# A change to a kernel

A Trainium2 kernel in raw Bass. Each change is traced through the code before it is run; then its result is given, and at the end why.

## The inputs

From the reference program:

~~~python
D_MODEL = 1024
BATCH = 1
SEQ = 512
DEPTH = 2
DA_HEADS = 4
DA_QK = 64
DA_V = 2 * DA_QK
DA_WIDTH = DA_HEADS * DA_V
ROPE_DIM = DA_QK // 4
ROPE_THETA = 500000.0
Q_BLOCK = 128
SC_WIDTH = 256
SC_CONV = 3
S5_WIDTH = 256
S5_GROUP = 16
S5_GROUPS = S5_WIDTH // S5_GROUP
S5_STATE = 64
M2_HEADS = 4
M2_HEAD_DIM = 64
M2_WIDTH = M2_HEADS * M2_HEAD_DIM
M2_GROUPS = 2
M2_STATE = 128
M2_CONV = 4
M2_CHUNK = 128
M2_XBC = M2_WIDTH + 2 * M2_GROUPS * M2_STATE
D_MIX = DA_WIDTH + SC_WIDTH + S5_WIDTH + M2_WIDTH
OFF_Q = 0
OFF_K = OFF_Q + DA_WIDTH
OFF_V = OFF_K + DA_WIDTH
OFF_SC = OFF_V + DA_WIDTH
OFF_S5 = OFF_SC + 3 * SC_WIDTH
OFF_M2Z = OFF_S5 + S5_WIDTH
OFF_M2XBC = OFF_M2Z + M2_WIDTH
OFF_M2DT = OFF_M2XBC + M2_XBC
D_PROJ = OFF_M2DT + M2_HEADS
D_FF = 2816
FFN_CONV = 3
EPS = 1e-6
kernel_name = "hybrid_parallel_heads_diffattn_shortconv_s5_ssd"
~~~

The reference program's inputs, by name, type and shape:

~~~text
x: float32 [1, 512, 1024]
ln1_g: float32 [2, 1024]
w_in: float32 [2, 1024, 3588]
qk_norm_g: float32 [2, 2, 64]
da_lambda: float32 [2, 4, 64]
subln_g: float32 [2, 128]
sc_conv_w: float32 [2, 3, 256]
s5_lam_re: float32 [2, 16, 64]
s5_lam_im: float32 [2, 16, 64]
s5_log_dt: float32 [2, 16]
s5_b_re: float32 [2, 16, 64, 16]
s5_b_im: float32 [2, 16, 64, 16]
s5_c_re: float32 [2, 16, 16, 64]
s5_c_im: float32 [2, 16, 16, 64]
s5_d: float32 [2, 256]
s5_w_glu: float32 [2, 256, 256]
s5_b_glu: float32 [2, 256]
m2_conv_w: float32 [2, 4, 768]
m2_conv_b: float32 [2, 768]
m2_dt_bias: float32 [2, 4]
m2_a_log: float32 [2, 4]
m2_d: float32 [2, 4]
m2_norm_g: float32 [2, 256]
w_out: float32 [2, 1280, 1024]
ln2_g: float32 [2, 1024]
ffn_w_gate: float32 [2, 1024, 2816]
ffn_w_up: float32 [2, 1024, 2816]
ffn_conv_w: float32 [2, 3, 2816]
ffn_w_down: float32 [2, 2816, 1024]
~~~

## The kernel

This version passes the check below. Parts that the changes do not touch are left out, as marked.

~~~python
from contextlib import ExitStack
import numpy as np
import concourse.bass as bass
from concourse import mybir
F32 = mybir.dt.float32
F32R = mybir.dt.float32r
BF16 = mybir.dt.bfloat16
ALU = mybir.AluOpType
ACT = mybir.ActivationFunctionType
AX = mybir.AxisListType.X
L = 2
D, T, P = 1024, 512, 128
KD = D // P
NQ = T // P
HEADS, QK = 4, 64
ROPE = 16
ROT0, ROT1 = QK - ROPE, QK + ROPE
THETA = 500000.0
SJ, SH = 8, 32
M2H, M2P = 4, 64
FF, FHALF = 22, 11
MIXC, MIXA, MIXB, MIXD = 0, 2, 6, 8
MIXED = 10
KLATE, KEARLY = MIXB, MIXED - MIXB
STEPS = HEADS * NQ
CH, NC = 4, T // 4
BLOCKS = 3
# ... lines 28 to 34 stand in the diff
GATES = 3
V_BANK = [0, 1, 6, 7]
HEAD_BANK = [0, 0, 2, 6]
WHOLE_MEAN = 5
EPS = 1e-6
NIN = 28
FINE, COARSE = 32, 16
NT = FINE + COARSE
NEG = -1e30
INV2PI = float(np.float32(1 / (2 * np.pi)))
ROUND = float(1.5 * 2**23)
C1 = 6.28125
C2 = float(np.float32(np.round((2 * np.pi - C1) * 2**21) / 2**21))
C3 = float(np.float32(2 * np.pi - C1 - C2))
PI_CAP = 3.1415925
CONSTS, _o = {}, 0
for _name, _n in [("ident", P), ("ones", P), ("tri", P), ("block", P), ("cap", P), ("pick", 4)]:
    CONSTS[_name] = slice(_o, _o + _n)
# ... lines 53 to 62 left out
for _name, _n in [("dal", 4 * QK), ("linit", 1), ("mask", P)]:
    PRE[_name] = slice(_o, _o + _n)
# ... lines 65 to 67 left out
def build(nc, A):
    with ExitStack() as ctx:
# ... lines 70 to 86 left out
        mh = sb("mh", [P, FHALF, T], F32R)
        ml = sb("ml", [P, FHALF, T], F32R)
        raw = sb("raw", [P, 2, FHALF * P])
        wh = sb("wh", [P, 2, FHALF * P], F32R)
        wl = sb("wl", [P, 2, FHALF * P], F32R)
# ... lines 92 to 96 left out
        sq_high, sq_low = [sb(f"sqk_{n}", [P, T], F32R, at=offsets["v"] + (2 + i) * T * 4) for i, n in enumerate(("high", "low"))]
# ... lines 98 to 102 left out
        sA, sB, sC, sD = [sb(f"s5{n}", [P, T], at=offsets["mh"] + i * T * 4) for i, n in enumerate("abcd")]
        powered = sb("s5_powered", [P, 2, SJ, CH, SH], at=offsets["mh"] + 4 * T * 4)
        y_turned = sb("s5_y", [P, 2, T], at=offsets["mh"] + 4 * T * 4)
        u_chunks = sb("s5_chunks", [P, SJ, NC], at=offsets["ml"] + 4 * T * 4)
        c_state = [sb(f"s5_states{i}", [P, SJ, CH, SH], at=offsets[n] + MIXD * T * 4) for i, n in enumerate(("ml", "mh"))]
        kernels = sb("s5_kernels", [P, 2, 2 * CH - 1, SH], at=offsets["mh"])
        product = sb("s5_product", [P, SJ, CH, SH], at=offsets["mh"] + 2 * T * 4)
        b_chunk = [sb(f"s5_inputs{n}", [P, BLOCKS, P], at=offsets[t] + (p * FHALF * P + KD * P) * 4)
                   for n, (t, p) in enumerate((t, p) for t in ("raw", "wh", "wl") for p in range(2))]
        sE, rotc, rots, s5t = [sb(f"s5{n}", [P, T], at=offsets["ml"] + i * T * 4) for i, n in enumerate("efgh")]
        ex = [sb(f"ex{i}", [P, T], at=offsets[n] + (FHALF - 1) * T * 4) for i, n in enumerate(("mh", "ml"))]
# ... lines 114 to 116 left out
        pre_end = [offsets["ml"] + MIXB * T * 4]
# ... lines 118 to 124 left out
        assert pre_end[0] <= offsets["ml"] + MIXD * T * 4
        pre_end[0] = offsets["ml"] + MIXD * T * 4
# ... lines 127 to 141 left out
        local = [sb(f"s5_local{i}", [P, 4, P], at=offsets["mh"] + (4 + i) * T * 4) for i in range(2)]
# ... lines 143 to 158 left out
        raw2 = sb("raw2", [P, FHALF * P], at=offsets["wglu"])
        raws = [raw[:, 0, :], raw[:, 1, :], raw2[:, :]]
        t_at = [offsets["qk"] + i * 3 * HT * 4 for i in range(2 * KW - 1)] + [offsets["G"] + 4 * T * 4]
        t_his = [sb(f"t_high{k}", [P, 3 * HT], F32R, at=t_at[KW + k]) for k in range(KW)]
        t_los = [sb(f"t_low{k}", [P, 3 * HT], F32R, at=t_at[k]) for k in range(KW)]
# ... lines 164 to 169 left out
        bank = [ctx.enter_context(nc.psum_tensor(f"bank{b}", [P, T], F32)) for b in range(8)]
# ... lines 171 to 180 left out
        unit_done, unit_out, resid = sem("unit_done"), sem("unit_out"), sem("resid")
        raw_full = [sem(f"raw_full{p}") for p in range(3)]
        pair_high, pair_low, pair_sub, pair_sum, pair_step, pair_read = [
            sem(n) for n in ("pair_high", "pair_low", "pair_sub", "pair_sum", "pair_step", "pair_read")]
        t_ready, t_high, t_low = sem("t_ready"), sem("t_high"), sem("t_low")
        wh_full, wh_free, wl_full = sem("wh_full"), sem("wh_free"), sem("wl_full")
# ... lines 187 to 222 left out
        g_ready, g_silu, h_ready, h_high, hid_ready = [
            sem(n) for n in ("g_ready", "g_silu", "h_ready", "h_high", "hid_ready")]
        def counter():
            at = {}
            def nth(s, k=1):
                at[s.num] = at.get(s.num, 0) + k
                return at[s.num]
# ... lines 230 to 238 left out
        def unit_out_of(l, s):
            return l * (NIN - NQ + 4 * FHALF) + s + 1
        def par_of(l, name, i=0, n=1):
            return par_all[:, l, PARAMS[name][0] + i:PARAMS[name][0] + i + n]
        G_FIRST, G_IN, G_OE, G_OL, G_GU, G_DN = (A["w_first"], KD * P), (A["w_in"], KD * P), \
            (A["w_oe"], KEARLY * P), (A["w_ol"], KLATE * P), \
            (A["w_gu"], KD * P), (A["w_dn"], FHALF * P)
        UNITS, UNIT_AT, PAIRS_AT = [], [], {}
        for _l in range(L):
            _first = len(UNITS)
            UNITS += [(G_FIRST, _l, i) for i in range(2)] + [(G_IN, _l, i) for i in range(NIN - 2)]
            UNITS += [(G_OE, _l, i) for i in range(8)] + [(G_OL, _l, i) for i in range(8)]
            for _h in range(2):
                UNITS += [(G_GU, _l, _h * 2 * FHALF + i) for i in range(2 * FHALF)]
                if (_l, _h) in PAIRED:
                    PAIRS_AT[len(UNITS)] = (_l, _h)
                else:
                    UNITS += [(G_DN, _l, _h * 8 + i) for i in range(8)]
            UNIT_AT += [(_l, i) for i in range(len(UNITS) - _first)]
        COLS = [group[1] for group, _, _ in UNITS]
        LAYER_AT = [UNIT_AT.index((_l, 0)) for _l in range(L)]
        STAGE = {_n: _st for _st, _n in enumerate(PAIRS_AT)}
        RAW, PAIR_RAW, _loads = [], [], [0, 0, 0]
        _turn = 0
        for _n in range(len(UNITS) + 1):
# ... lines 264 to 269 left out
            if _n < len(UNITS):
                _loads[(_n + _turn) % 2] += 1
                RAW.append(((_n + _turn) % 2, _loads[(_n + _turn) % 2]))
        def pair_of(n):
            if n - 1 in STAGE:
                return 4 * STAGE[n - 1] + 3
            return 4 * STAGE[n] + 3 if n in STAGE else None
# ... lines 277 to 280 left out
        def _(sp):
            def weights(g):
                (src, cols), l, i = UNITS[g]
                if g in STAGE:
                    sp.wait_ge(pair_sub, PAIR_SUBS * pair_of(g))
                elif g - 1 in STAGE:
                    sp.wait_ge(pair_sub, PAIR_SUBS * (pair_of(g) + 1))
                elif g >= 2:
                    sp.wait_ge(wl_full, g - 1)
                s = UNIT_AT[g][1] - 4
                if 16 <= s < 24:
                    sp.wait_ge(unit_out, unit_out_of(l, s))
                    for to, of in ((0, 1), (1, 0)):
                        sp.dma_start(partner[s % 2][ROT0 + to:ROT1:2, :],
                                     G[ROT0 + of:ROT1:2, s % 2, :]).then_inc(partner_in[s % 2], 16)
                r = RAW[g][0]
                sp.dma_start(raws[r][:, 0:cols], src[l, i]).then_inc(raw_full[r], 16)
            def pair_weights(n):
                l, half = PAIRS_AT[n]
                for i in range(KD):
                    j = 4 * STAGE[n] + (i - 3) // 2
                    if 1 <= i <= 2:
                        sp.wait_ge(wl_full, n - 2 + i)
                    elif i >= 3 and (i - 3) % 2 == 0:
                        sp.wait_ge(pair_sum, PAIR_SUMS * (j + 1))
                    elif i >= 3:
                        sp.wait_ge(pair_sub, PAIR_SUBS * (j + 1))
                    r = PAIR_RAW[KD * STAGE[n] + i][0]
                    sp.dma_start(raws[r], A["w_dn"][l, half * KD + i]).then_inc(raw_full[r], 16)
            sp.dma_start(rates[:, :], A["rates"]).then_inc(rates_loaded, 16)
            sp.dma_start(par_all[:, :, :], A["par"]).then_inc(par_loaded, 16)
            for i in range(KD):
                sp.dma_start(x[:, i, :], A["x"][:, i, :]).then_inc(x_loaded[i], 16)
# ... lines 314 to 316 left out
            sp.dma_start(cst[:, :], A["cst"]).then_inc(cst_loaded, 16)
            sp.dma_start(pre[:, :, :], A["pre"]).then_inc(pre_loaded, 16)
            for g in range(2, len(UNITS)):
# ... lines 320 to 323 left out
                if s == 2:
                    if l:
                        sp.wait_ge(glu_full, 2 * l)
                    sp.dma_start(bmat[:, :, :, :], A["bmat"][l]).then_inc(mats_full, 16)
                    sp.dma_start(wglu[:, :, :], A["wglu"][l]).then_inc(mats_full, 16)
                if g == 2:
                    sp.dma_start(rotary[:, :, :], A["rotary"]).then_inc(late_loaded, 16)
                    sp.dma_start(cmat[:, :, :, :], A["cmat"]).then_inc(late_loaded, 16)
                if 11 <= s <= 14:
                    i = (s - 11) // 2
                    if s % 2:
                        sp.wait_ge(unit_out, unit_out_of(l, 8 + i))
                    for r in range(2 * (s - 11) % 4, 2 * (s - 11) % 4 + 2):
                        for j in range(4):
                            sp.dma_start(u_chunks[SH * r:SH * r + SH, 4 * i + j, :],
                                         u[SH * j:SH * j + SH, i, (CH - 1 - r) * NC:(CH - r) * NC]).then_inc(chunked[i], 16)
                if s in (20, 21, 26, 27):
                    i = (s - 20) // 6
                    if s in (20, 26):
                        sp.wait_ge(y_copied, 2 * l + i + 1)
                    for t in range(2 * ((s - 20) % 6), 2 * ((s - 20) % 6) + 2):
                        for j in range(4):
                            sp.dma_start(y_turned[SH * j:SH * j + SH, i, t * NC:(t + 1) * NC],
# ... lines 347 to 353 stand in the diff
        def _(pool):
            nth = counter()
            own, owned = chain(pool_own)
            tt = nc.gpsimd.tensor_tensor
            unit = iter(range(len(UNITS)))
            temp_free = []
            def low():
                g = next(unit)
                p, cols = g % 2, COLS[g]
# ... lines 363 to 369 stand in the diff
                   ALU.subtract).then_inc(wl_full, 1)
            def pair_lows(n):
# ... lines 372 to 385 stand in the diff
            def after(i):
                own(i)
                pool.wait_ge(pool_own, owned())
            def table(l, i, c):
                if i == c == 0:
                    pool.wait_ge(unit_out, unit_out_of(l, 0))
                shape, js = [P, 4, COARSE, FINE // CH], slice(4 * i, 4 * i + 4)
                coarse = [rot[:, l, k, js, FINE:NT].unsqueeze(3).broadcast_to(shape) for k in range(2)]
                fine = [rot[:, l, k, js, 0:FINE:CH].unsqueeze(2).broadcast_to(shape) for k in range(2)]
                out, t = [k[:, :].rearrange("p (j a b) -> p j a b", j=4, a=COARSE) for k in (tab[i][c], s5t)]
                own(tt(out, coarse[c], fine[0], ALU.mult))
                after(tt(t, coarse[1 - c], fine[1], ALU.mult))
                w = tt(tab[i][c][:, :], tab[i][c][:, :], s5t[:, :], ALU.add if c else ALU.subtract)
                if c:
                    w.then_inc(tab_full, 1)
                    pool.wait_ge(tab_full, 2 * l + i + 1)
# ... lines 402 to 451 left out
            for l in range(L):
# ... lines 453 to 480 left out
                for half in range(2):
                    for _ in range(2 * FHALF):
                        low()
                    if (l, half) in PAIRED:
                        pair_lows(UNIT_AT.index((l, NIN + 16 + 2 * FHALF)) if half == 0 else len(UNITS))
# ... lines 486 to 489 left out
        def _(pe):
            mm = nc.tensor.matmul
# ... lines 492 to 494 left out
            number = iter(range(len(UNITS)))
# ... lines 496 to 501 left out
            def unit(b, K, hi, lo, out, ready=None, within=None, each=None):
# ... lines 503 to 508 left out
                for part, ks in enumerate(parts):
                    for k in ks:
# ... lines 511 to 514 left out
                        mm(bank[b][:, :], wh[:, p, k * P:(k + 1) * P], lo[:, k, :], start=(k == 0), stop=False)
                        if ready is not None:
                            w = mm(bank[b][:, :], wh[:, p, k * P:(k + 1) * P], hi[:, k, :], start=False, stop=False)
                    if ready is None:
                        for k in ks:
                            w = mm(bank[b][:, :], wh[:, p, k * P:(k + 1) * P], hi[:, k, :], start=False, stop=False)
# ... lines 521 to 526 left out
                    for k in ks:
                        w = mm(bank[b][:, :], wl[:, p, k * P:(k + 1) * P], hi[:, k, :], start=False, stop=(k == K - 1))
                w.then_inc(unit_done, 1)
            def units(n, K, hi, lo, out, ready=None, first=0, banks=2):
                for i in range(first, first + n):
                    unit(i % banks, K, hi, lo, out, ready if i == 0 else None)
            def pairs(n):
                for j in range(4 * STAGE[n], 4 * STAGE[n] + 4):
                    first = j % 4 == 0
                    r, q, v2, s = PAIR_BANKS[j % 2]
                    high, low, sub, step, read = [k * j for k in (PAIR_HIGHS, PAIR_LOWS, PAIR_SUBS, PAIR_STEPS, PAIR_READS)]
                    k1, k2 = slice(0, KW), slice(KW, 2 * KW)
                    ta, tb = slice(0, HT), slice(HT, T)
                    def claim_pair(b, read_at):
                        if b in free_at:
                            pe.wait_ge(*free_at[b])
                        free_at[b] = (pair_read, read + read_at)
                    def moving(name, part):
                        if name == "x":
                            return [(mh, ml)[part][:, k, ta] for k in range(KW)]
                        if name == "t1":
                            return [(mh, ml)[part][:, k, tb] for k in range(KW)]
                        if name == "b21":
                            return [(mh, ml)[part][:, KW + k, ta] for k in range(KW)]
                        if name == "b22":
                            return [(mh, ml)[part][:, KW + k, tb] for k in range(KW)]
                        t = ("t2", "t3", "t4").index(name)
                        return [(t_his, t_los)[part][k][:, t * HT:(t + 1) * HT] for k in range(KW)]
                    def run(out, w, at, name, part, start=False, stop=False):
                        for k, b in enumerate(moving(name, part)):
                            i = mm(out, w[:, at[0], at[1] + k * P:at[1] + (k + 1) * P], b, start=start and k == 0,
                                   stop=stop and k == KW - 1, skip_group_check=True)
                        return i
                    def high_passes(out, at, name, start):
                        run(out, wh, at, name, 1, start=start)
                        return run(out, wh, at, name, 0)
                    def low_pass(out, at, name):
                        return run(out, wl, at, name, 0, stop=True)
                    def last_tile(out, p, cols, start):
                        at = slice(2 * WB, FHALF * P)
# ... lines 567 to 580 stand in the diff
                    pe.wait_ge(pair_low, low + 2)
                    low_pass(bank[q][:, ta], (0, WB), "b21").then_inc(pair_step, 1)
# ... lines 583 to 589 stand in the diff
                    high_passes(bank_s, (1, 0), "t1", True).then_inc(pair_step, 1)
                    pe.wait_ge(pair_sub, sub + 1)
# ... lines 592 to 614 stand in the diff
                    pe.wait_ge(ones_ready, 1)
                    claim(7, act_free[7])
                pe.wait_ge(sq_full, nth(sq_full))
                w = mm(bank[7][:, :], ones0[:, :], G[:, k % 2, :], start=(k == 0), stop=(k == KD - 1))
                w.then_inc(*((sq_summed, 1) if k < KD - 1 else (act_bank[7], 1)))
            def rms_sum():
                nth(sq_full, KD)
                pe.wait_ge(sq_free, nth(sq_free, KD))
                claim(7, act_free[7])
                mm(bank[7][:, :], ones, ssum[:, :], start=True, stop=True).then_inc(act_bank[7], 1)
            def dt_rows():
                pe.wait_ge(wdt_ready, nth(wdt_ready))
                claim(5, dve_free[5])
                for k in range(KD):
                    r = SH * (k % 4)
                    w = mm(bank[5][r:r + SH, :], wdt[:, k, :], x[:, k, :], start=(k < 4), stop=(k >= 4))
                w.then_inc(dve_bank[5], 1)
            def dt_turn():
                pe.wait_ge(dve_free[5], raised(dve_free[5], 0))
                claim(5, dve_free[5])
                for t in range(NQ):
                    w = mm(bank[5][:, t * M2H:(t + 1) * M2H], G[:, 5, t * P:(t + 1) * P], pick, start=True, stop=True)
# ... lines 637 to 645 left out
            def s5_kernels(l):
                pe.wait_ge(cf_ready, nth(cf_ready))
                claim(6, kernels_copied)
                for i in range(2):
                    for c in range(2):
                        for j in range(4):
                            w = mm(bank[6][SH * j:SH * j + SH, i * P:(i + 1) * P], cf[:, c, 4 * i + j, :],
# ... lines 653 to 661 left out
            def s5_in(l, i):
# ... lines 663 to 666 left out
                for c in range(2):
                    for j in range(4):
                        k = c * SJ + 4 * i + j
                        w = mm(bank[2 + c][:, j * NC:(j + 1) * NC], b_chunk[k // BLOCKS][:, k % BLOCKS, :],
                               u_chunks[:, 4 * i + j, :], start=True, stop=True)
                    w.then_inc(dve_bank[2 + c], 1)
            def s5_out(l, i):
# ... lines 674 to 676 left out
                for j in range(4):
                    mm(bank[y][:, j * NC:(j + 1) * NC], local[i][:, j, :], u_chunks[:, 4 * i + j, :], start=(j == 0), stop=False)
                pe.wait_ge(states_ready, 2 * (l + 1))
                for c, (state, ready, read) in enumerate(((sE, s5x_ready, s5x_read), (s5im, s5im_ready, s5_summed))):
                    pe.wait_ge(ready, nth(ready))
                    for j in range(4):
                        w = mm(bank[y][:, j * NC + 1:(j + 1) * NC], c_state[c][:, 4 * i + j].rearrange("p a b -> p (a b)"),
                               state[:, j * NC:(j + 1) * NC - 1], start=False, stop=(c == 1 and j == 3))
                    w.then_inc(read, 1)
            def s5_glu():
                pe.wait_ge(gelu_done, nth(gelu_done, 2))
                for i in range(2):
                    claim(i, glu_full)
                    for k in range(2):
                        w = mm(bank[i][:, :], wglu[:, k, i * P:(i + 1) * P], u[:, k, :], start=(k == 0), stop=(k == 1))
                    w.then_inc(act_bank[i], 1)
            def m2_sums():
                pe.wait_ge(adt_ready, nth(adt_ready))
                claim(7, dve_free[7])
                mm(bank[7][:, 0:16], tri, adt, start=True, stop=True)
                mm(bank[7][:, 16:32], ones, adt, start=True, stop=True).then_inc(dve_bank[7], 1)
# ... lines 698 to 703 left out
            def m2_states(t):
# ... lines 705 to 707 left out
                for g in range(2):
                    c = (2 * (t % 2) + g) * P
                    w = mm(bank[5][:, c:c + P], xbt[:, t, 2 + g, :],
# ... lines 711 to 713 left out
            def m2_scores(g):
                claim(7, dve_free[7])
                for t in range(NQ):
                    c = slice(t * P, (t + 1) * P)
                    w = mm(bank[7][:, c], xbc[:, 2 + g, c], xbc[:, 4 + g, c], start=True, stop=True)
                w.then_inc(dve_bank[7], 1)
            def m2_decays(h):
                claim(4, m2_exp)
                for t in range(NQ):
                    c = slice(t * P, (t + 1) * P)
                    w = mm(bank[4][:, c], adt[:, t * M2H + h:t * M2H + h + 1].broadcast_to([P, P]), tri,
                           start=True, stop=True)
                w.then_inc(dve_bank[4], 1)
            def m2_apply(i):
# ... lines 728 to 732 left out
                heads = [(2 * i + e, slice(M2P * e, M2P * e + M2P), *m2buf[e]) for e in range(2)]
                for t in range(NQ):
                    c = slice(t * P, (t + 1) * P)
                    for h, r, decayed, _ in heads:
                        w = mm(bank[5][r, c], xbt[:, t, i, r], decayed[:, c], start=True, stop=(t == 0))
                    if t > 0:
                        for h, r, _, decayed_c in heads:
                            w = mm(bank[5][r, c], hst[:, t - 1, h, :], decayed_c[:, c], start=False, stop=True)
                w.then_inc(mix_read, 2)
            def m2_norm():
                claim(7, act_free[7])
                for i in range(2):
                    pe.wait_ge(m2sq_ready, nth(m2sq_ready))
                    w = mm(bank[7][:, :], ones, xbc[:, 2 + i, :], start=(i == 0), stop=(i == 1))
                w.then_inc(act_bank[7], 1)
            def qk_mean(l, t):
                if t == WHOLE_MEAN:
                    pe.wait_ge(sqk_ready, 8 * l + t + 1)
                    claim(4, qk_done)
                    mm(bank[4][:, :], block1, G[:, 2, :], start=True, stop=True).then_inc(act_bank[4], 1)
# ... lines 753 to 757 left out
                mm(bank[4][:, :], block_r[:, :], sq_high[:, :], start=True, stop=False)
                mm(bank[4][:, :], block_r[:, :], sq_low[:, :], start=False, stop=True).then_inc(act_bank[4], 1)
            def v_unit(l, j):
# ... lines 761 to 763 left out
                passes = ((xl, wh), (xh, wh), (xh, wl))
                for part, (x_part, w_part) in enumerate(passes):
                    if part == 2:
                        pe.wait_ge(wl_full, g + 1)
                    for t in (2, 3, 0, 1):
                        if j == part == 0:
                            claim(V_BANK[t], v_ready)
                        for k in range(2):
                            w = mm(bank[V_BANK[t]][:, :], x_part[:, 2 * j + k, t * P:(t + 1) * P],
# ... lines 773 to 778 left out
                    if part == 2:
                        w.then_inc(unit_done, 1)
            def token_norm():
                claim(4, token_ready)
                for t in range(NQ):
                    w = mm(bank[4][:, t:t + 1], rbc[:, t * P:(t + 1) * P], ident[:, 0:1], start=True, stop=True)
                w.then_inc(act_bank[4], 1)
            def scores(n):
                h, q = n // NQ, n % NQ
                banks = (2, 3, 6, 7)[2 * (n % 2):2 * (n % 2) + 2]
                rows = [slice(QK * c, QK * c + QK) for c in range(2)]
                qs = [qk[r, 2 * h, q * P:(q + 1) * P] for r in rows]
                last = slice(q * P, (q + 1) * P)
                for b in banks:
                    claim(b, exp_done)
                if q:
                    for c, b in enumerate(banks):
                        mm(bank[b][:, 0:q * P], qs[c], qk[rows[c], 2 * h + 1, 0:q * P], start=True, stop=True)
                for c, b in enumerate(banks):
                    mm(bank[b][:, last], qs[c], qk[rows[c], 2 * h + 1, last], start=True, stop=False)
                for b in banks:
                    mm(bank[b][:, last], cbf[:, 0, :], cbf[:, 1, :], start=False, stop=True).then_inc(dve_bank[b], 1)
# ... lines 801 to 806 left out
            def attend(l, n):
# ... lines 808 to 813 left out
                for k in range(q + 1):
                    w = mm(bank[5][:, q * P:(q + 1) * P], v[:, k, h * P:(h + 1) * P],
# ... lines 816 to 818 left out
            def head_sum(b):
                pe.wait_ge(osq_ready, nth(osq_ready))
                claim(b, head_ln)
                mm(bank[b][:, :], ones, pad[:, 0, 4:4 + T], start=True, stop=True).then_inc(act_bank[b], 1)
            early_hi, early_lo = mh[:, MIXB:MIXED, :], ml[:, MIXB:MIXED, :]
            for l in range(L):
# ... lines 825 to 915 left out
                units(8, KLATE, mh, ml, resid, mixed_ready)
                unit(0, KD, xh, xl, unit_out, xk_ready)
                unit(1, KD, xh, xl, unit_out, within=rms_sum)
                units(2 * FHALF - 2, KD, xh, xl, unit_out, first=2, banks=4)
                pairs(UNIT_AT.index((l, NIN + 16 + 2 * FHALF)))
                units(2 * FHALF, KD, xh, xl, unit_out, banks=4)
                if (l, 1) in PAIRED:
                    pairs(len(UNITS))
                else:
                    units(8, FHALF, mh, ml, resid, hid_ready)
        @blk.scalar
        def _(act):
            fn = nc.scalar.activation
            nth = counter()
            unit = iter(range(len(UNITS)))
            normed = iter(range(KD * (2 * L)))
            def flat(ap):
                return ap.rearrange("p a b -> p (a b)")
            def prep(n=1):
                for _ in range(n):
                    g = next(unit)
                    p, cols = g % 2, COLS[g]
                    r, n = RAW[g]
# ... lines 939 to 945 stand in the diff
            def pair_high_part(j, p, to, of):
                fn(wh[:, p, to], raws[PAIR_RAW[2 * j + p][0]][:, of], ACT.Copy).then_inc(pair_high, 1)
            def pair_freed(n, j, p, step):
                if j % 4:
                    act.wait_ge(pair_step, PAIR_STEPS * (j - 1) + step)
                else:
                    act.wait_ge(wh_free, n - 1 + p)
                    act.wait_ge(wl_full, n - 1 + p)
            def pair_loaded(j, p):
                r, n = PAIR_RAW[2 * j + p]
                act.wait_ge(raw_full[r], 16 * n)
# ... lines 957 to 972 stand in the diff
            def pair_third(j):
# ... lines 974 to 979 stand in the diff
            def norm_tile(l, k, gain, arrived=None):
                n, p = next(normed), k % 2
                if arrived is None:
                    act.wait_ge(resid, nth(resid))
                else:
                    act.wait_ge(arrived[k], 16)
                fn(xh[:, k, :], x[:, k, :], ACT.Copy, scale=par_of(l, gain, k)).then_inc(xh_full, 1)
                if arrived is None:
                    if n - 1 > KD:
                        act.wait_ge(sq_free, n - 1 - KD)
                elif k >= 2:
                    act.wait_ge(sq_summed, k - 1)
                fn(G[:, p, :], x[:, k, :], ACT.Square).then_inc(sq_full, 1)
            logged = counter()
            def rsqrt_mean(out, b, n, done):
                fn(out, bank[b][:, :], ACT.Ln, scale=1.0 / n, bias=eps).then_inc(act_free[b], 1)
# ... lines 996 to 1003 left out
            def emit(tile, buf):
                act.wait_ge(em_full, nth(em_full))
                fn(mh[:, tile, :], buf, ACT.Copy).then_inc(em_high, 1)
# ... lines 1007 to 1019 left out
            for l in range(L):
# ... lines 1021 to 1045 left out
                def s5_weights(out, cols, done):
                    act.wait_ge(act_bank[6], nth(act_bank[6]))
                    fn(out, cols, ACT.Copy).then_inc(done, 1)
                def s5_inputs(n):
                    cols = min(BLOCKS, 2 * SJ - BLOCKS * n) * P
                    s5_weights(b_chunk[n][:].rearrange("p a b -> p (a b)")[:, 0:cols], bank[6][:, 0:cols], b_copied)
# ... lines 1052 to 1057 left out
                def v_copy(t):
                    if t == 1:
                        act.wait_ge(unit_done, LAYER_AT[l] + NIN)
# ... lines 1061 to 1172 left out
                head_square()
                prep()
                head_log(HEAD_BANK[HEADS - 1])
                head_rms(HEADS - 1)
                emit(MIXA + HEADS - 1, ssum[:, :])
                prep()
                nth(resid, KD)
                for k in range(KD):
                    norm_tile(l, k, "g2")
                    prep()
                prep()
                rms()
                def ffn_tile(half, i):
                    paired = (l, half) in PAIRED
                    last = paired and i == FHALF - 1
                    if (half or i) and not last:
                        prep()
# ... lines 1190 to 1199 stand in the diff
                    fn(mh[:, i, :], kept[i][:, :] if paired and i < KW else G[:, 3, :], ACT.Copy).then_inc(h_high, 1)
                    if paired and KW <= i < 2 * KW:
                        act.wait_ge(t_ready, nth(t_ready))
# ... lines 1203 to 1213 stand in the diff
                    for i in range(FHALF):
                        ffn_tile(half, i)
                        if half == 1 and i == 7 and l + 1 < L:
                            phase_sines(l + 1)
                if l + 1 < L:
                    for k in range(KD):
                        norm_tile(l + 1, k, "g1")
                        prep()
        @blk.vector
        def _(dve):
            nth = counter()
            own, owned = chain(dve_own)
            tt, ts, stt = nc.vector.tensor_tensor, nc.vector.tensor_scalar, nc.vector.scalar_tensor_tensor
            copy = nc.vector.tensor_copy
            MUL, ADD, SUB = ALU.mult, ALU.add, ALU.subtract
            outs, sums = counter(), counter()
            freed = counter()
# ... lines 1231 to 1245 left out
            def scaled(out, b, order="p t -> p t", **sizes):
                dve.wait_ge(unit_done, nth(unit_done))
# ... lines 1248 to 1264 left out
            def emit_low(tile, buf):
                dve.wait_ge(em_high, nth(em_high))
                tt(ml[:, tile, :], buf, mh[:, tile, :].bitcast(F32), SUB).then_inc(mixed_ready, 1)
            def residual(o, p):
                dve.wait_ge(unit_done, nth(unit_done))
# ... lines 1270 to 1344 left out
            def s5_phases(l, part):
                ph, kk, lo = [flat(t[:]) for t in phases[l]]
                shape, js = [P, SJ, NT], slice(l * SJ, (l + 1) * SJ)
# ... lines 1348 to 1463 left out
            def m2_turned(t):
                b, hc = (4, 7)[t % 2], slice(t * M2H, (t + 1) * M2H)
# ... lines 1466 to 1560 left out
            def t_parts(k):
                half_a, half_b = slice(0, HT), slice(HT, T)
                dve.wait_ge(h_ready, nth(h_ready, 0))
                after(tt(bank[5][:, half_a], G[:, 3, half_b], kept[k][:, half_b], SUB))
                tt(bank[4][:, half_a], bank[5][:, half_a], kept[k][:, half_a], SUB)
                tt(bank[4][:, half_b], G[:, 3, half_a], bank[5][:, half_a], SUB).then_inc(t_ready, 1)
            def t_rest(k):
                dve.wait_ge(t_high, nth(t_high))
                tt(t_los[k][:, 0:HT], bank[5][:, 0:HT], t_his[k][:, 0:HT].bitcast(F32), SUB)
                tt(t_los[k][:, HT:3 * HT], bank[4][:, :], t_his[k][:, HT:3 * HT].bitcast(F32), SUB).then_inc(t_low, 1)
            def pair_raws(j):
                return [raws[PAIR_RAW[2 * j + p][0]] for p in range(2)]
            a_first, a_next, a_both = slice(0, WB), slice(WB, 2 * WB), slice(0, 2 * WB)
            def pair_sums(j):
                a, b = pair_raws(j)
                r, n = PAIR_RAW[2 * j + 1]
                dve.wait_ge(raw_full[r], 16 * n)
                dve.wait_ge(pair_high, PAIR_HIGHS * j + 2)
                tt(b[:, a_first], b[:, a_first], b[:, a_next], ADD).then_inc(pair_sum, 1)
                dve.wait_ge(pair_low, PAIR_LOWS * j + 1)
                dve.wait_ge(pair_sum, PAIR_SUMS * j + 1)
                tt(a[:, a_first], b[:, a_first], a[:, a_first], SUB).then_inc(pair_sum, 1)
                dve.wait_ge(pair_low, PAIR_LOWS * j + 2)
                dve.wait_ge(pair_sum, PAIR_SUMS * j + 2)
                tt(a[:, a_next], a[:, a_next], a[:, a_first], SUB).then_inc(pair_sum, 1)
            def pair_rest(p, to, of):
                tt(wl[:, p, to], of, wh[:, p, to].bitcast(F32), SUB).then_inc(pair_sub, 1)
            def pair_first_rest(j):
                dve.wait_ge(pair_high, PAIR_HIGHS * j + 4)
                if j % 4:
                    dve.wait_ge(pair_step, PAIR_STEPS * j)
                pair_rest(1, a_first, pair_raws(j)[1][:, a_first])
            def pair_add(j, step, done, out, b, broadcast=False):
                dve.wait_ge(pair_step, PAIR_STEPS * j + step)
                if done:
                    dve.wait_ge(pair_read, PAIR_READS * j + done)
# ... lines 1597 to 1620 stand in the diff
                w0 = half * FHALF * 3
                dve.wait_ge(unit_out, n)
                taps(G[:, 0, :], 0, [par_of(l, "ffw", i * 3 + (w0 + k)) for k in range(3)]).then_inc(g_ready, 1)
                if paired and i > KW:
                    t_rest(i - 1 - KW)
                last = paired and i == FHALF - 1
# ... lines 1627 to 1633 stand in the diff
                if paired and i < KW:
                    after(tt(h, G[:, 1, :], G[:, 2, :], MUL))
                    tt(h[:, HT:T], h[:, HT:T], h[:, 0:HT], SUB).then_inc(h_ready, 1)
                else:
                    tt(h, G[:, 1, :], G[:, 2, :], MUL).then_inc(h_ready, 1)
# ... lines 1639 to 1646 stand in the diff
                    pair_end(j)
# ... lines 1648 to 1653 stand in the diff
            s5_angles()
            dve.wait_ge(par_loaded, 16)
            parameters(0)
            for k in range(KD):
                low_tile(0, k, "g1")
                if k:
                    s5_phases(0, k - 1)
            s5_phases(0, 7)
            s5_phases(0, 8)
            s5_decay()
            s5_values(0)
            for l in range(L):
                dve.wait_ge(rms_ready, 2 * l + 1)
                for i in range(2):
                    scaled(z[:, i, :], i)
                dt_scaled()
                for s in range(2, NIN):
# ... lines 1671 to 1748 left out
                    if s >= NIN - NQ:
                        nth(unit_done)
# ... lines 1751 to 1793 left out
                for i in range(FHALF):
                    ffn_tile(l, 0, i)
                for i in range(FHALF):
# ... lines 1797 to 1827 left out
def layout(inp):
# ... lines 1829 to 1844 left out
    dn = np.stack([units(inp["ffn_w_down"], h * FHALF, FHALF) for h in range(2)], axis=1).reshape(L, 16, P, FHALF * P)
# ... lines 1846 to 1914 left out
~~~

## The check

Each version is built for the chip and then run in the instruction-level simulator with its race detector on. The run must end, and the outputs must be finite and agree with the reference within bounds. A version can fail by a data race, a semaphore race, a deadlock, NaN or inf, wrong values, a read of memory that it has not written, or a refusal by the build. The simulator fills memory that was never written with NaN and refuses most reads of bytes that still belong to an earlier tile.

## Change 1, to the kernel above

~~~diff
--- before.py
+++ after.py
@@ -28,7 +28,7 @@
 KW, HT = FHALF // 2, T // 2
 WB = KW * P
 PAIRED = [(0, 0), (1, 0), (1, 1)]
-PAIR_STEPS, PAIR_HIGHS, PAIR_LOWS, PAIR_SUBS, PAIR_SUMS, PAIR_READS = 13, 6, 3, 3, 4, 6
+PAIR_STEPS, PAIR_HIGHS, PAIR_LOWS, PAIR_SUBS, PAIR_SUMS, PAIR_READS = 13, 6, 3, 4, 4, 6
 PAIR_BANKS = [(6, 7, 4, 5), (2, 3, 0, 1)]
 GROUPS = -(-2 * SJ // BLOCKS)
 BESIDE = [1, 5, 7, 9, 13, STEPS - 1]
@@ -347,7 +347,7 @@
                                          y_chunk[i][SH * t:SH * t + SH, j * NC:(j + 1) * NC]).then_inc(y_back[i], 16)
             pair_weights(len(UNITS))
             for i in range(KD):
-                sp.wait_ge(pair_read, PAIR_READS * (4 * STAGE[len(UNITS)] + i // 2) + 5 + i % 2)
+                sp.wait_ge(pair_read, PAIR_READS * (4 * STAGE[len(UNITS)] + i // 2) + 4 + 2 * (i % 2))
                 sp.dma_start(A["out"][:, i, :], x[:, i, :]).then_inc(out_done, 16)
             sp.wait_ge(out_done, 16 * KD)
         @blk.gpsimd
@@ -363,7 +363,7 @@
                 pool.wait_ge(wh_full, g + 1)
                 j = pair_of(g)
                 if j is not None:
-                    pool.wait_ge(pair_step, PAIR_STEPS * j + (13 if g - 1 in STAGE else 11))
+                    pool.wait_ge(pair_step, PAIR_STEPS * j + (13 if g - 1 in STAGE else 10))
                 elif g >= 2:
                     pool.wait_ge(unit_done, g - 1)
                 tt(wl[:, p, 0:cols], raws[RAW[g][0]][:, 0:cols], wh[:, p, 0:cols].bitcast(F32),
@@ -372,14 +372,14 @@
                 for j in range(4 * STAGE[n], 4 * STAGE[n] + 4):
                     first = j % 4 == 0
                     for i, (p, load, cols, freed) in enumerate((
-                            (0, 2 * j, slice(0, WB), 9), (0, 2 * j, slice(WB, FHALF * P), 11),
-                            (1, 2 * j + 1, slice(WB, FHALF * P), 7))):
+                            (0, 2 * j, slice(0, WB), 8), (0, 2 * j, slice(WB, FHALF * P), 11),
+                            (1, 2 * j + 1, slice(WB, FHALF * P), 11))):
                         pool.wait_ge(pair_high, PAIR_HIGHS * j + i + 1)
                         if first:
                             pool.wait_ge(unit_done, n - 1 + p)
                         else:
                             pool.wait_ge(pair_step, PAIR_STEPS * (j - 1) + freed)
-                        if i == 2:
+                        if i == 2 and not first:
                             pool.wait_ge(pair_sub, PAIR_SUBS * j + 1)
                         tt(wl[:, p, cols], raws[PAIR_RAW[load][0]][:, cols], wh[:, p, cols].bitcast(F32),
                            ALU.subtract).then_inc(pair_low, 1)
@@ -567,14 +567,14 @@
                         mm(out, wh[:, p, at], ml[:, FHALF - 1, cols], start=start, stop=False, skip_group_check=True)
                         mm(out, wh[:, p, at], mh[:, FHALF - 1, cols], start=False, stop=False, skip_group_check=True)
                         return mm(out, wl[:, p, at], mh[:, FHALF - 1, cols], start=False, stop=True, skip_group_check=True)
-                    bank_r, bank_s = bank[r][:, ta], bank[s][:, ta]
+                    bank_r, bank_s, bank_s3 = bank[r][:, ta], bank[s][:, ta], bank[q][:, tb]
                     pe.wait_ge(pair_high, high + 1)
                     if first:
                         pe.wait_ge(hid_ready, nth(hid_ready, 2 * KW))
                     claim_pair(r, 6)
                     high_passes(bank_r, (0, 0), "x", True)
                     pe.wait_ge(pair_high, high + 2)
-                    claim_pair(q, 5)
+                    claim_pair(q, 4)
                     high_passes(bank[q][:, ta], (0, WB), "b21", True).then_inc(pair_step, 1)
                     pe.wait_ge(pair_low, low + 1)
                     low_pass(bank_r, (0, 0), "x").then_inc(pair_step, 1)
@@ -583,7 +583,7 @@
                     pe.wait_ge(pair_high, high + 3)
                     if first:
                         pe.wait_ge(t_low, nth(t_low, KW))
-                    claim_pair(v2, 3)
+                    claim_pair(v2, 5)
                     high_passes(bank[v2][:, ta], (1, WB), "t4", True)
                     pe.wait_ge(pair_high, high + 4)
                     claim_pair(s, 2)
@@ -592,23 +592,24 @@
                     low_pass(bank_s, (1, 0), "t1").then_inc(pair_step, 1)
                     pe.wait_ge(pair_low, low + 3)
                     low_pass(bank[v2][:, ta], (1, WB), "t4").then_inc(pair_step, 1)
+                    pe.wait_ge(pair_high, high + 5)
+                    pe.wait_ge(pair_read, read + 1)
+                    high_passes(bank_r, (0, 0), "t2", False).then_inc(pair_step, 1)
+                    pe.wait_ge(pair_sub, sub + 2)
+                    low_pass(bank_r, (0, 0), "t2").then_inc(pair_step, 1)
+                    high_passes(bank_s3, (0, WB), "b22", True).then_inc(pair_step, 1)
+                    pe.wait_ge(pair_sub, sub + 3)
+                    low_pass(bank_s3, (0, WB), "b22").then_inc(pair_step, 1)
                     if first:
                         pe.wait_ge(hid_ready, nth(hid_ready))
                     for p, b in ((0, q), (1, v2)):
                         last_tile(bank[b][:, ta], p, ta, False)
                         w = last_tile(bank[b][:, tb], p, tb, True)
                     w.then_inc(pair_step, 1)
-                    pe.wait_ge(pair_high, high + 5)
-                    pe.wait_ge(pair_read, read + 1)
-                    high_passes(bank_r, (0, 0), "t2", False).then_inc(pair_step, 1)
-                    pe.wait_ge(pair_sub, sub + 2)
-                    low_pass(bank_r, (0, 0), "t2").then_inc(pair_step, 1)
-                    high_passes(bank[q][:, tb], (0, WB), "b22", False).then_inc(pair_step, 1)
-                    low_pass(bank[q][:, tb], (0, WB), "b22").then_inc(pair_step, 1)
                     pe.wait_ge(pair_high, high + 6)
-                    pe.wait_ge(pair_read, read + 4)
+                    pe.wait_ge(pair_read, read + 3)
                     high_passes(bank_r, (1, 0), "t3", False).then_inc(pair_step, 1)
-                    pe.wait_ge(pair_sub, sub + 3)
+                    pe.wait_ge(pair_sub, sub + 4)
                     low_pass(bank_r, (1, 0), "t3").then_inc(pair_step, 1)
             def first_square(k):
                 if k == 0:
@@ -939,7 +940,7 @@
                     act.wait_ge(raw_full[r], 16 * n)
                     j = pair_of(g)
                     if j is not None:
-                        act.wait_ge(pair_step, PAIR_STEPS * j + (12 if g - 1 in STAGE else 10))
+                        act.wait_ge(pair_step, PAIR_STEPS * j + (12 if g - 1 in STAGE else 9))
                     elif g >= 2:
                         act.wait_ge(wh_free, g - 1)
                     fn(wh[:, p, 0:cols], raws[r][:, 0:cols], ACT.Copy).then_inc(wh_full, 1)
@@ -957,16 +958,17 @@
             A_FIRST, A_REST, A_BOTH = slice(0, WB), slice(WB, FHALF * P), slice(0, 2 * WB)
             def pair_first(n, j):
                 pair_loaded(j, 0)
-                pair_freed(n, j, 0, 8)
+                pair_freed(n, j, 0, 7)
                 if j % 4:
                     act.wait_ge(pair_sub, PAIR_SUBS * (j - 1) + 2)
                 pair_high_part(j, 0, A_FIRST, A_FIRST)
-                pair_freed(n, j, 0, 10)
+                pair_freed(n, j, 0, 11)
                 pair_high_part(j, 0, A_REST, A_REST)
             def pair_second(n, j):
                 pair_loaded(j, 1)
-                pair_freed(n, j, 1, 7)
+                pair_freed(n, j, 1, 11)
                 pair_high_part(j, 1, A_REST, A_REST)
+            def pair_sum_high(n, j):
                 pair_freed(n, j, 1, 12)
                 act.wait_ge(pair_sum, PAIR_SUMS * j + 1)
                 pair_high_part(j, 1, A_FIRST, A_FIRST)
@@ -974,6 +976,7 @@
                 act.wait_ge(pair_sum, PAIR_SUMS * j + 3)
                 act.wait_ge(pair_step, PAIR_STEPS * j + 1)
                 pair_high_part(j, 0, A_BOTH, A_BOTH)
+            def pair_fourth(j):
                 act.wait_ge(pair_sum, PAIR_SUMS * j + 4)
                 act.wait_ge(pair_step, PAIR_STEPS * j + 4)
                 pair_high_part(j, 1, A_FIRST, slice(WB, 2 * WB))
@@ -1190,10 +1193,12 @@
                     n = UNIT_AT.index((l, NIN + 16 + 2 * FHALF)) if half == 0 else len(UNITS)
                     if last:
                         pair_first(n, 4 * STAGE[n])
+                        pair_second(n, 4 * STAGE[n])
                     act.wait_ge(g_ready, nth(g_ready))
                     fn(G[:, 1, :], G[:, 0, :], ACT.Silu).then_inc(g_silu, 1)
                     if last:
-                        pair_second(n, 4 * STAGE[n])
+                        pair_sum_high(n, 4 * STAGE[n])
+                        pair_third(4 * STAGE[n])
                     else:
                         prep()
                     act.wait_ge(h_ready, nth(h_ready))
@@ -1203,11 +1208,13 @@
                         fn(t_his[i - KW][:, 0:HT], bank[5][:, 0:HT], ACT.Copy)
                         fn(t_his[i - KW][:, HT:3 * HT], bank[4][:, :], ACT.Copy).then_inc(t_high, 1)
                     if last:
-                        pair_third(4 * STAGE[n])
+                        pair_fourth(4 * STAGE[n])
                         for j in range(4 * STAGE[n] + 1, 4 * STAGE[n] + 4):
                             pair_first(n, j)
                             pair_second(n, j)
+                            pair_sum_high(n, j)
                             pair_third(j)
+                            pair_fourth(j)
                         if half == 0:
                             prep(2)
                 for half in range(2):
@@ -1597,24 +1604,28 @@
                 if broadcast:
                     b = b.unsqueeze(1).broadcast_to([P, 2, HT])
                 tt(out, out, b, ADD).then_inc(pair_read, 1)
+            def pair_middle(j):
+                a, r, o = pair_raws(j)[0], bank[PAIR_BANKS[j % 2][0]], 2 * (j % 4)
+                pair_add(j, 2, 0, x[:, o, 0:HT], r[:, 0:HT])
+                dve.wait_ge(pair_high, PAIR_HIGHS * j + 5)
+                dve.wait_ge(pair_step, PAIR_STEPS * j + 3)
+                pair_rest(0, a_first, a[:, a_first])
+                pair_rest(0, a_next, a[:, a_next])
             def pair_end(j):
                 a, b = pair_raws(j)
                 r, q, v2, s = [bank[n] for n in PAIR_BANKS[j % 2]]
                 o = 2 * (j % 4)
                 half_a, half_b = slice(0, HT), slice(HT, T)
-                pair_add(j, 2, 0, x[:, o, half_a], r[:, half_a])
-                dve.wait_ge(pair_high, PAIR_HIGHS * j + 5)
-                dve.wait_ge(pair_step, PAIR_STEPS * j + 3)
-                pair_rest(0, a_both, a[:, a_both])
                 dve.wait_ge(pair_low, PAIR_LOWS * j + 3)
                 tt(b[:, a_next], b[:, a_next], a[:, a_first], SUB).then_inc(pair_sum, 1)
                 pair_add(j, 5, 0, x[:, o:o + 2, half_b], s[:, half_a], True)
-                pair_add(j, 7, 2, x[:, o + 1, :], v2[:, :])
                 dve.wait_ge(pair_high, PAIR_HIGHS * j + 6)
+                dve.wait_ge(pair_step, PAIR_STEPS * j + 6)
                 pair_rest(1, a_first, b[:, a_next])
-                pair_add(j, 9, 2, x[:, o, half_b], r[:, half_a])
-                pair_add(j, 11, 4, x[:, o, :], q[:, :])
-                pair_add(j, 13, 3, x[:, o + 1, :].rearrange("p (h t) -> p h t", h=2), r[:, half_a], True)
+                pair_add(j, 8, 2, x[:, o, half_b], r[:, half_a])
+                pair_add(j, 11, 3, x[:, o, :], q[:, :])
+                pair_add(j, 11, 2, x[:, o + 1, :], v2[:, :])
+                pair_add(j, 13, 5, x[:, o + 1, :].rearrange("p (h t) -> p h t", h=2), r[:, half_a], True)
             def ffn_tile(l, half, i):
                 paired = (l, half) in PAIRED
                 n = scaled(pad[:, 0, 4:4 + T], 2 * i % 4)
@@ -1627,7 +1638,10 @@
                 if last:
                     j = 4 * STAGE[UNIT_AT.index((l, NIN + 16 + 2 * FHALF)) if half == 0 else len(UNITS)]
                     pair_sums(j)
+                    pair_first_rest(j)
                 n = scaled(G[:, 2, :], 2 * i % 4 + 1)
+                if last:
+                    pair_middle(j)
                 dve.wait_ge(g_silu, nth(g_silu))
                 dve.wait_ge(unit_out, n)
                 h = kept[i][:, :] if paired and i < KW else G[:, 3, :]
@@ -1639,8 +1653,6 @@
                 nth(h_ready)
                 if paired and KW <= i < 2 * KW:
                     t_parts(i - KW)
-                if last:
-                    pair_first_rest(j)
                 dve.wait_ge(h_high, nth(h_high))
                 tt(ml[:, i, :], h, mh[:, i, :].bitcast(F32), SUB).then_inc(hid_ready, 1)
                 if last:
@@ -1648,6 +1660,7 @@
                     for j in range(j + 1, j + 4):
                         pair_sums(j)
                         pair_first_rest(j)
+                        pair_middle(j)
                         pair_end(j)
             own(nc.vector.memset(pad[:, :, :], 0.0))
             dve.wait_ge(rates_loaded, 16)
~~~

### Trace

1. Hunks in order.
 - Constants: `PAIR_SUBS` 3 to 4.
 - SP output loop: `pair_read` offset 5/6 becomes 4/6.
 - Pool `low`: step 11 becomes 10. `pair_lows`: freed steps become 8, 11, 11, and the `pair_sub` wait is skipped when `first`.
 - PE `pairs`: `bank_s3 = bank[q][:, tb]`; claims q 4 and v2 5; t2 and b22 move ahead of the last tile; t3 waits for read+3 and sub+4.
 - ACT: `prep` step 10 becomes 9; `pair_first`/`pair_second` steps become 7, 11, 11; new `pair_sum_high` and `pair_fourth`; new call order in `ffn_tile`.
 - DVE: new `pair_middle`; `pair_end` reordered; in `ffn_tile`, `pair_first_rest(j)` moves ahead of `scaled(G[:, 2, :], ...)`.

2. Renumber PE's increments of `pair_step`.
 - Unchanged: 1 b21 high, 2 x low, 3 b21 low, 4 t1 high, 5 t1 low, 6 t4 low.
 - New: 7 t2 high, 8 t2 low, 9 b22 high, 10 b22 low, 11 last tiles, 12 t3 high, 13 t3 low.
 The total stays 13, so multiples of `PAIR_STEPS` still hold.

3. Count `pair_sub` on DVE. `pair_first_rest` gives 1, `pair_middle` gives 2 and 3, and `pair_rest(1, a_first, b[:, a_next])` gives 4. PE waits sub+1 for t1 low, +2 for t2 low, +3 for b22 low and +4 for t3 low. For j=0 these are 1, 2, 3, 4; for j=3 they are 13 to 16. The constant agrees.

4. Count `pair_read`. The order is x from r (1), s broadcast (2), r at step 8 (3), q (4), v2 (5), r at step 13 (6). Claims r 6, q 4, v2 5, s 2 match. PE rewrites r with t2 after read+1 and with t3 after read+3. SP stores even tiles after read 4, the last write of `x[:, o]`, and odd tiles after 6. These agree.

5. Weight buffers between pairs j-1 and j.
 - `wh[:, 0, A_FIRST]` waits for step 7 (t2 high) and sub +2, the DVE read of that part.
 - `A_REST` waits for step 11, which follows b22 low and sub+3, so DVE's a_next read is covered.
 - Pool's `wl[:, 0, 0:WB]` waits for step 8 (t2 low); the rest waits for 11.
 - `wl[:, 1, a_first]` in `pair_end` waits for step 6, after t1 low at 5.
 For j not first, `pair_first_rest` waits for `PAIR_STEPS * j`, which is all of j-1. The middle trips are ordered.

6. Can the first pair of a stage deadlock? ACT runs high 1, 2, 3, Silu, high 4, then `pair_third`, which waits for sum 3 and step 1. DVE raises `g_ready` before `pair_sums`. Step 1 needs `hid_ready` from ten earlier tiles and highs 1 and 2. `pair_middle` needs steps 2 and 3, thus lows 1 and 2 from Pool, and high 5, which ACT issues before its `h_ready` wait. PE needs the last tile's `hid_ready` only ahead of step 11. `t_low` for the fifth t comes from `t_rest(4)` at i = 10, ahead of `pair_sums`. No cycle appears.

7. Take the moved `pair_first_rest(j)` with j%4 == 0. It writes `wl[:, 1, a_first]`, columns 0 to 639, and waits only for `pair_high` +4. Who read those bytes last? In layer 0 the stage starts at n = 28 + 16 + 44 = 88. Unit 87 has p = 1, and its low pass reads `wl[:, p, k * P:(k + 1) * P]` for k 0 to 7, columns 0 to 1023. Its completion is `unit_done` 88.

8. Does any wait reach DVE from `unit_done` 88?
 - DVE: the scaled read of the gate tile takes `unit_done` 87. The next `scaled(G[:, 2, :], ...)`, which waits for 88, now comes after the write.
 - `pair_sums` waits for lows 1 and 2. Pool's entries for those have p = 0 and wait for `unit_done, n - 1 + p` = 87. Only low 3 waits for 88, and DVE waits for low 3 only in `pair_end`.
 - ACT's high 4 follows `pair_freed(n, j, 1, 12)`, which on the first pair is `wh_free` 88 and `wl_full` 88. `wl_full` is Pool's write of wl, not PE's read. The `wh_free` increment of `unit` is in a left-out line; the printed lines place wh's last use ahead of the wl matmuls, and `v_unit` likewise reads wl in a separate last part.
 - SP's raw loads wait for `wl_full` 87 and 88.
 So nothing printed orders unit 87's low pass before DVE's write. In the earlier version the `scaled` wait stood in front and closed this. Engines synchronise only through semaphores, as the Trainium skill's architecture page states, so this is a write against an unordered PE read. Every paired stage has it.

9. Does Pool's dropped wait for `first` matter too? Its write is `wl[:, 1, WB:]`, behind `unit_done` 88, disjoint from a_first. It reads raw columns from WB on; DVE rewrites `b[:, a_next]` only after low 3. That one is safe.

10. Now q's bank. b21 writes ta with start=True. Then `high_passes(bank_s3, (0, WB), "b22", True)` starts tb in the same bank. The Trainium skill's PSUM page says such a start clears the written bits of the whole bank over the quadrants written, so ta's bits go clear. Next, `last_tile(bank[b][:, ta], p, ta, False)` overwrites b21's sum in ta. Then `w = last_tile(bank[b][:, tb], p, tb, True)` overwrites b22 in tb. `pair_add(j, 11, 3, x[:, o, :], q[:, :])` therefore adds only the last tile's product. Previously the last tile started tb and b22 accumulated on it with False. Here the b21 and b22 products are lost on every pair: finite, wrong values on every schedule.

11. Weighing. Two faults stand. The q bank loss makes the output wrong on any schedule, but shows only when outputs are compared at the end. The unordered write of `wl[:, 1, a_first]` against unit 87's low pass is met earlier, in layer 0, and a detector that follows semaphores should report it whatever the timing. If it judges only by real overlap, PE may have finished and the wrong values would surface instead. The forecast is a data race first, with wrong values as the fallback.

Verdict before the run: it fails with a data race (chance of passing: 2 in 100).

### Result

The version failed with a data race.

~~~text
RaceCondition: Single-core race (core 0)
WRITE(wl_56) without proper synchronization with prior op READ(wl_56) which is PE instruction #1805, but this WRITE is only synchronized with PE instructions through #1804.
Prior Instruction I-3837 :  PE Matmult wait:S[wl_full]>=66 out=[dt.float32@bank1_set:[[512, 128], [1, 512]]] in=[dt.float32r@xh_50_set:[[4096, 128], [1, 512]], dt.float32r@wl_56_set+1408:[[2816, 128], [1, 128]]] start_tensor_calc=False stop_tensor_calc=False tile_size=(128, 128) tile_position=(0, 0) 
Current Instruction I-11967 : DVE TensorTensor wait:S[pair_high]>=4 out=[dt.float32r@wl_56_set+1408:[[2816, 128], [1, 640]]] in=[dt.float32@raw_54_set:[[2816, 128], [1, 640]], dt.float32@wh_55_set+1408:[[2816, 128], [1, 640]]] op=AluOpType.subtract  update:S[pair_sub]++1
~~~

## Trying a fix

Steps 7 and 8 found it, but 2 * FHALF is 22, not 44: n is 66, and the reader is unit 65 (wl_full 66, bank 1). DVE's write at wl offset 1408 needs unit_done 66 first. Step 10's q bank loss also needs mending.

~~~diff
--- before.py
+++ after.py
@@ -598,5 +598,5 @@
                     pe.wait_ge(pair_sub, sub + 2)
                     low_pass(bank_r, (0, 0), "t2").then_inc(pair_step, 1)
-                    high_passes(bank_s3, (0, WB), "b22", True).then_inc(pair_step, 1)
+                    high_passes(bank_s3, (0, WB), "b22", False).then_inc(pair_step, 1)
                     pe.wait_ge(pair_sub, sub + 3)
                     low_pass(bank_s3, (0, WB), "b22").then_inc(pair_step, 1)
@@ -605,5 +605,5 @@
                     for p, b in ((0, q), (1, v2)):
                         last_tile(bank[b][:, ta], p, ta, False)
-                        w = last_tile(bank[b][:, tb], p, tb, True)
+                        w = last_tile(bank[b][:, tb], p, tb, b == v2)
                     w.then_inc(pair_step, 1)
                     pe.wait_ge(pair_high, high + 6)
@@ -1639,4 +1639,5 @@
                     j = 4 * STAGE[UNIT_AT.index((l, NIN + 16 + 2 * FHALF)) if half == 0 else len(UNITS)]
                     pair_sums(j)
+                    dve.wait_ge(unit_done, nth(unit_done, 0) + 1)
                     pair_first_rest(j)
                 n = scaled(G[:, 2, :], 2 * i % 4 + 1)
~~~

The added wait is the one that the next `scaled` makes anyway, so unit 65's reads precede the write and no cycle appears. In bank q, b21's start clears the bits of both halves; b22 then overwrites tb, and the last tile accumulates on both, as `s5_out` does with one start per bank. The counts of all semaphores stay as they are. What remains is a hidden race in the reordered pairs or in a left-out line. Chance of passing: 85 in 100.

The patched version passed the check.

The passing run confirms that the patched version meets no race, no deadlock and no wrong value in the simulator; it was not run on a chip. The patch cures both faults. It gives up only the unsafe overlap of the first pair's early write with the end of the last unit before each paired stage; the reordering stands. The wait and the two bank q edits were run together, so none is proven alone. The try guesses at no left-out line.

## Why change 1 failed

The deciding rule is on the Trainium skill's architecture page: engines run unsynchronised and only semaphores order them. Before the change, `dve.wait_ge(unit_done, nth(unit_done))` inside `scaled` stood ahead of `pair_first_rest(j)` and covered the whole low pass of the unit before the stage. The change put the call ahead of that wait, so a chip could load overwritten weights and give wrong sums; that run was not made.

For bank q the rule is the one of step 10: a start clears the bits of the whole bank over the quadrants written, so one start, b21's, serves both halves.

The trace in hindsight. The forecast of a data race was right. Step 8 decided it: no printed wait carries the completion of the last unit before the stage to DVE ahead of its write. The message closes the doubt whether the detector needs real overlap: it reports missing synchronisation.

Step 8 leaned on a left-out line for the `wh_free` increment, and said so; step 6 also passes over the left-out rest of `scaled` and the left-out `taps`.

Step 10's loss in bank q follows from that bank-wide clear. The failing run stopped before showing it, and no run tested it alone. In the patched version `b22` and the last tile's `tb` half in bank q start with False. The start that stays in v2 is harmless: the `ta` half is complete by then.

The unit numbers in steps 7 and 8, and the 88 in step 9, are false. With `FF, FHALF = 22, 11`, `NIN + 16 + 2 * FHALF` is 28 + 16 + 22 = 66, not 88. Where they say 87 and 88, read 65 and 66; the relations between the waits stand, since unit 65 also has p = 1.

To carry over. When a buffer access is moved ahead of another statement on its engine, check whether a wait inside that statement was the only order against a conflicting access on another engine, above all on the first trip, where the per-iteration wait is skipped.
